# Output projection re-blocked by input pairs into four shared PSUM accumulators, with operand buffers swapped between layers and the unit order rearranged

A Trainium2 kernel in Tile, reviewed for correctness before it was run.

## The reference

~~~python
import math
import jax, jax.numpy as jnp
from jax import lax
import numpy as np
D_MODEL = 1024
BATCH = 1
SEQ = 256
DEPTH = 2
MEM_LEN = 256
HEAD_DIM = 64
EPS = 1e-6
A_WIDTH = D_MODEL // 2
A_HEADS = A_WIDTH // HEAD_DIM
MOBA_BLOCK = 256
MOBA_TOPK = 3
MOBA_QCHUNK = 64
B_HEADS = 4
B_VW = D_MODEL // 4
B_DV = B_VW // B_HEADS
B_DK = B_DV // 2
B_KW = B_HEADS * B_DK
GATE_RANK = 16
GATE_TEMP = 16.0
GLA_CHUNK = 64
M_WIDTH = D_MODEL // 4
M_HEADS = 4
M_DH = M_WIDTH // M_HEADS
IN_SPLITS = (A_WIDTH, A_WIDTH, A_WIDTH, A_WIDTH,
             B_KW, B_KW, B_VW, B_VW, GATE_RANK,
             M_WIDTH, M_WIDTH)
IN_PROJ = sum(IN_SPLITS)
kernel_name = "hymba_moba_gla_mem_hybrid"
def rms_norm(t, g):
    tf = t.astype(jnp.float32)
    y = tf * lax.rsqrt(jnp.mean(tf * tf, axis=-1, keepdims=True) + EPS)
    return (y * g.astype(jnp.float32)).astype(t.dtype)
def split_heads(t, n):
    b, s, w = t.shape
    return t.reshape(b, s, n, w // n).transpose(0, 2, 1, 3)
def merge_heads(t):
    b, h, s, d = t.shape
    return t.transpose(0, 2, 1, 3).reshape(b, s, h * d)
def alibi_slopes(n_heads):
    return jnp.asarray([2.0 ** (-8.0 * (i + 1) / n_heads) for i in range(n_heads)], jnp.float32)
def moba_attention(q, k, v):
    bsz, nh, s, d = q.shape
    nb = -(-s // MOBA_BLOCK)
    sp = nb * MOBA_BLOCK
    pad = ((0, 0), (0, 0), (0, sp - s), (0, 0))
    q, k, v = jnp.pad(q, pad), jnp.pad(k, pad), jnp.pad(v, pad)
    kb = k.reshape(bsz, nh, nb, MOBA_BLOCK, d)
    vb = v.reshape(bsz, nh, nb, MOBA_BLOCK, d)
    kmean = jnp.mean(kb.astype(jnp.float32), axis=3)
    slopes = alibi_slopes(nh)
    scale = d ** -0.5
    nsel = min(MOBA_TOPK, nb)
    n_qc = sp // MOBA_QCHUNK
    qc = q.reshape(bsz, nh, n_qc, MOBA_QCHUNK, d).transpose(2, 0, 1, 3, 4)
    blk_ar = jnp.arange(MOBA_BLOCK, dtype=jnp.int32)
    gather = jax.vmap(jax.vmap(lambda tb, ib: tb[ib]))
    def one_chunk(args):
        qi, c = args
        t0 = c * MOBA_QCHUNK
        qblk = t0 // MOBA_BLOCK
        pos_q = t0 + jnp.arange(MOBA_QCHUNK, dtype=jnp.int32)
        gate = jnp.einsum('bhqd,bhnd->bhqn', qi.astype(jnp.float32), kmean)
        past = jnp.arange(nb, dtype=jnp.int32) < qblk
        gate = jnp.where(past, gate, -jnp.inf)
        _, idx = lax.top_k(gate, nsel)
        valid = idx < qblk
        k_sel = gather(kb, idx)
        v_sel = gather(vb, idx)
        s_past = jnp.einsum('bhqd,bhqjsd->bhqjs', qi, k_sel,
                            preferred_element_type=jnp.float32) * scale
        pos_k_past = idx[..., None] * MOBA_BLOCK + blk_ar
        dist_past = (pos_q[None, None, :, None, None] - pos_k_past).astype(jnp.float32)
        s_past = s_past - slopes[None, :, None, None, None] * dist_past
        s_past = jnp.where(valid[..., None], s_past, -jnp.inf)
        k_own = lax.dynamic_slice_in_dim(kb, qblk, 1, axis=2)[:, :, 0]
        v_own = lax.dynamic_slice_in_dim(vb, qblk, 1, axis=2)[:, :, 0]
        pos_k_own = qblk * MOBA_BLOCK + blk_ar
        dist_own = (pos_q[:, None] - pos_k_own[None, :]).astype(jnp.float32)
        s_own = jnp.einsum('bhqd,bhsd->bhqs', qi, k_own,
                           preferred_element_type=jnp.float32) * scale
        s_own = s_own - slopes[None, :, None, None] * dist_own
        s_own = jnp.where(dist_own >= 0, s_own, -jnp.inf)
        logits = jnp.concatenate([s_past.reshape(bsz, nh, MOBA_QCHUNK, nsel * MOBA_BLOCK), s_own], -1)
        p = jax.nn.softmax(logits, axis=-1).astype(v.dtype)
        p_past = p[..., :nsel * MOBA_BLOCK].reshape(bsz, nh, MOBA_QCHUNK, nsel, MOBA_BLOCK)
        p_own = p[..., nsel * MOBA_BLOCK:]
        return (jnp.einsum('bhqjs,bhqjsd->bhqd', p_past, v_sel)
                + jnp.einsum('bhqs,bhsd->bhqd', p_own, v_own))
    out = lax.map(one_chunk, (qc, jnp.arange(n_qc, dtype=jnp.int32)))
    out = out.transpose(1, 2, 0, 3, 4).reshape(bsz, nh, sp, d)
    return out[:, :, :s]
def gla_attention(q, k, v, log_a):
    bsz, nh, s, dk = q.shape
    dv = v.shape[-1]
    nc = s // GLA_CHUNK
    def to_chunks(t):
        return t.astype(jnp.float32).reshape(bsz, nh, nc, GLA_CHUNK, t.shape[-1]).transpose(2, 0, 1, 3, 4)
    mask = jnp.tril(jnp.ones((GLA_CHUNK, GLA_CHUNK), dtype=bool))
    def step(state, inp):
        qc, kc, vc, gc = inp
        b = jnp.cumsum(gc, axis=-2)
        o_inter = jnp.einsum('bhcd,bhde->bhce', qc * jnp.exp(b), state)
        diff = b[:, :, :, None, :] - b[:, :, None, :, :]
        decay = jnp.exp(jnp.where(mask[None, None, :, :, None], diff, -jnp.inf))
        att = jnp.einsum('bhid,bhjd,bhijd->bhij', qc, kc, decay)
        o_intra = jnp.einsum('bhij,bhje->bhie', att, vc)
        b_last = b[:, :, -1:, :]
        new_state = (jnp.exp(b_last[:, :, 0, :, None]) * state
                     + jnp.einsum('bhcd,bhce->bhde', kc * jnp.exp(b_last - b), vc))
        return new_state, o_inter + o_intra
    state0 = jnp.zeros((bsz, nh, dk, dv), jnp.float32)
    _, out = lax.scan(step, state0, (to_chunks(q), to_chunks(k), to_chunks(v), to_chunks(log_a)))
    out = out.transpose(1, 2, 0, 3, 4).reshape(bsz, nh, s, dv)
    return out.astype(v.dtype)
def mem_attention(q, mk, mv):
    scale = q.shape[-1] ** -0.5
    logits = jnp.einsum('bhqd,bhmd->bhqm', q, mk, preferred_element_type=jnp.float32) * scale
    p = jax.nn.softmax(logits, axis=-1).astype(mv.dtype)
    return jnp.einsum('bhqm,bhmd->bhqd', p, mv)
def setup_inputs(seed: int = 0) -> dict:
    key = jax.random.key(seed)
    ks = jax.random.split(key, 16)
    f32 = jnp.float32
    def gain(k, shape):
        return 1.0 + 0.02 * jax.random.normal(k, shape, f32)
    return {
        "x": jax.random.normal(ks[0], (BATCH, SEQ, D_MODEL), f32),
        "mem": jax.random.normal(ks[1], (BATCH, MEM_LEN, D_MODEL), f32),
        "g_pre": gain(ks[2], (DEPTH, D_MODEL)),
        "w_in": jax.random.normal(ks[3], (DEPTH, D_MODEL, IN_PROJ), f32) * D_MODEL ** -0.5,
        "g_q_moba": gain(ks[4], (DEPTH, HEAD_DIM)),
        "g_k_moba": gain(ks[5], (DEPTH, HEAD_DIM)),
        "w_gate_up": jax.random.normal(ks[6], (DEPTH, GATE_RANK, B_KW), f32) * GATE_RANK ** -0.5,
        "b_gate_up": 0.1 * jax.random.normal(ks[7], (DEPTH, B_KW), f32),
        "g_gla_out": gain(ks[8], (DEPTH, B_DV)),
        "g_mem": gain(ks[9], (DEPTH, D_MODEL)),
        "w_mem_kv": jax.random.normal(ks[10], (DEPTH, D_MODEL, 2 * M_WIDTH), f32) * D_MODEL ** -0.5,
        "g_q_mem": gain(ks[11], (DEPTH, M_DH)),
        "g_k_mem": gain(ks[12], (DEPTH, M_DH)),
        "w_out": jax.random.normal(ks[13], (DEPTH, D_MODEL, D_MODEL), f32) * (D_MODEL * 2 * DEPTH) ** -0.5,
    }
def reference(x, mem, g_pre, w_in, g_q_moba, g_k_moba, w_gate_up, b_gate_up, g_gla_out,
              g_mem, w_mem_kv, g_q_mem, g_k_mem, w_out):
    split_idx = [int(i) for i in np.cumsum(IN_SPLITS)[:-1]]
    for l in range(DEPTH):
        h = rms_norm(x, g_pre[l])
        u = h @ w_in[l]
        (qa, ka, va, ga, qb, kb, vb, gb, rb, qm, gm) = jnp.split(u, split_idx, axis=-1)
        qa_h = rms_norm(split_heads(qa, A_HEADS), g_q_moba[l])
        ka_h = rms_norm(split_heads(ka, A_HEADS), g_k_moba[l])
        oa = merge_heads(moba_attention(qa_h, ka_h, split_heads(va, A_HEADS))) * jax.nn.silu(ga)
        z = rb @ w_gate_up[l] + b_gate_up[l]
        log_a = jax.nn.log_sigmoid(z.astype(jnp.float32)) / GATE_TEMP
        qb_h = split_heads(qb, B_HEADS) * (B_DK ** -0.5)
        ob = gla_attention(qb_h, split_heads(kb, B_HEADS), split_heads(vb, B_HEADS),
                           split_heads(log_a, B_HEADS))
        ob = merge_heads(rms_norm(ob, g_gla_out[l])) * jax.nn.silu(gb)
        mkv = rms_norm(mem, g_mem[l]) @ w_mem_kv[l]
        mk, mv = jnp.split(mkv, 2, axis=-1)
        qm_h = rms_norm(split_heads(qm, M_HEADS), g_q_mem[l])
        mk_h = rms_norm(split_heads(mk, M_HEADS), g_k_mem[l])
        om = merge_heads(mem_attention(qm_h, mk_h, split_heads(mv, M_HEADS))) * jax.nn.silu(gm)
        x = x + jnp.concatenate([oa, ob, om], axis=-1) @ w_out[l]
    return x
_drawn_inputs = setup_inputs
def setup_inputs(seed=0):
    import zlib
    import numpy as np
    out = dict(_drawn_inputs(seed))
    spreads = {}
    factors = {'mem': 2.72,
     'g_pre': 5.843,
     'g_q_moba': 8.0,
     'g_k_moba': 8.0,
     'w_gate_up': 2.781,
     'b_gate_up': 6.282,
     'g_gla_out': 8.0,
     'g_mem': 8.0,
     'g_q_mem': 8.0,
     'g_k_mem': 8.0}
    for name, (base, spread) in spreads.items():
        noise = np.random.default_rng([zlib.crc32(name.encode()), seed]).standard_normal(out[name].shape)
        drawn = base * np.exp(spread * noise) if base else spread * noise
        out[name] = __import__('jax').numpy.asarray(drawn.astype(out[name].dtype))
    for name, factor in factors.items():
        out[name] = (out[name] * factor).astype(out[name].dtype)
    return out
~~~

## The kernel before

This version passed the check below.

Parts that the change does not touch are left out, as marked.

~~~python
from contextlib import ExitStack
import numpy as np
import concourse.bass as bass
import concourse.tile as tile
from concourse import bacc, mybir
from concourse._compat import with_exitstack
from concourse.bass_utils import run_bass_kernel_spmd
F32 = mybir.dt.float32
F32R = mybir.dt.float32r
AF = mybir.ActivationFunctionType
ALU = mybir.AluOpType
AX = mybir.AxisListType.X
P = 128
L = 2
KT = 8
T = 256
EPS = 1e-6
NPRM = 23
LEVELS = (32, 16, 8, 4, 2, 1)
GRANULES = ("kq", "qa0", "ka0", "va0", "qm", "qa1", "ka1", "va1", "ga0", "ga1", "gb", "gm")
UNITS = (("ga0", "va0 va1", "qa0 ka0", "mk mv", "qm", "qa1", "ka1", "gm", "ga1", "gb"),
         ("mk mv", "qa0 ka0", "ga0", "qm", "qa1 ka1", "va0 va1", "gm", "ga1", "gb"))
KORD = ((6, 7, 1, 0, 2, 3, 4, 5), (7, 6, 0, 1, 2, 3, 4, 5))
PR = {'a0': 6, 'a1': 8, 'm': 9, 'v': 5, 'qk': 8, 'vr': 7, 'gla': 6, 'g': 7}
PAIRK = 0
SPLIT = 6
MEMPRIO = 6
WARM = 6
CHUNKS = ((0, 1), (1, 2), (2, 4), (4, 6), (6, 8))
LANDS = ((3600, 4300, 5000), (4600, 5200, 5600), (6100, 6800, 7500), (8200, 8900, 9600), (10300, 11000, 11700))
ENTER, LEAVE, CROSS = 89.0, 189.0, 60.0
SLACK, HOLD = 0.0, 700.0
C_ID = 0
C_MASK = 128
C_DIAG = 128 + 80
C_HEAD = C_DIAG + 32
N_CONST = C_HEAD + 4
class Plan:
    LAT = {"P": 200, "V": 160, "S": 185, "G": 180, "D": 2100.0}
    def __init__(self):
        self.free = dict.fromkeys(self.LAT, 0.0)
# ... lines 42 to 45 left out
        self.shape = "full"
    def spawn(self, gen, prio=0):
        self.ready.append(Task(gen, prio))
    def begin(self, t, eng):
        if eng != "P" or t.mode == "main":
            after, mode = t.after, "full"
        else:
            mode = t.mode
            after = t.after + SLACK + (HOLD if mode != "full" and self.shape == "full" else 0)
        s = max(after, self.free[eng])
        if eng == "P" and mode != self.shape:
            s += ENTER if self.shape == "full" else LEAVE if mode == "full" else CROSS
        return s
# ... lines 59 to 86 left out
    def step(self, t):
        while True:
# ... lines 89 to 93 left out
            if kind == "op":
# ... lines 95 to 99 left out
                return
            if kind == "wait":
                ev = req[1]
                if ev.time is None:
                    ev.waiters.append(t)
                    return
                t.value = ev.time
            elif kind == "acq":
                pool, n = req[1], req[2]
                if len(pool.slots) < n:
                    pool.waiters.append((t, n))
                    return
                t.value = pool.take(n)
# ... lines 113 to 115 left out
class Event:
    def __init__(self, plan):
        self.plan, self.time, self.waiters, self.data = plan, None, [], None
    def set(self, time, data=None):
        self.time, self.data = time, data
        for t in self.waiters:
# ... lines 122 to 124 left out
class Slots:
    def __init__(self, plan, slots):
        self.plan, self.slots, self.waiters = plan, [(0.0, i, s) for i, s in enumerate(slots)], []
    def take(self, n):
        self.slots.sort(key=lambda s: s[:2])
        got, self.slots = self.slots[:n], self.slots[n:]
        return got, max(g[0] for g in got)
    def release(self, got, time):
        self.slots += [(time, g[1], g[2]) for g in got]
        while self.waiters:
            w = min(self.waiters, key=lambda w: -w[0].base)
            if len(self.slots) < w[1]:
                return
            self.waiters.remove(w)
            w[0].value = self.take(w[1])
            self.plan.ready.append(w[0])
@with_exitstack
def trunk(ctx, tc, xp_d, memT_d, wvr_d, win_d, wmkv_d, wout_d, wup_d, cst_d, nb_d, out_d):
    nc = tc.nc
    cp = ctx.enter_context(tc.tile_pool(name="cp", bufs=1))
    sp = ctx.enter_context(tc.tile_pool(name="sp", bufs=1))
    psp = ctx.enter_context(tc.tile_pool(name="psp", bufs=1, space=bass.MemoryType.PSUM))
    V, S, G, TE = nc.vector, nc.scalar, nc.gpsimd, nc.tensor
    plan = Plan()
    uid = [0]
    def small(shape, nm):
        uid[0] += 1
        return sp.tile([P] + shape, F32, name="%s_%d" % (nm, uid[0]))
    def big(shape, nm, dt=F32, parts=P):
        return cp.tile([parts] + shape, dt, name=nm)
    def pool(n, make):
        return Slots(plan, [make(i) for i in range(n)])
    def ev():
        return Event(plan)
    xp = big([L * NPRM + KT * T], "xp")
    xT = xp[:, L * NPRM:].rearrange("p (k t) -> p k t", t=T)
    xh, xl = big([KT, T], "xh", F32R), big([KT, T], "xl", F32R)
    oh, ol = big([KT, T], "oh", F32R), big([KT, T], "ol", F32R)
    prm, cst = xp[:, :L * NPRM].rearrange("p (l n) -> p l n", n=NPRM), big([N_CONST], "cst")
    wup = big([L, P], "wup", parts=16)
    nb = big([8, T], "nb")
    ident = cst[:, C_ID:C_ID + P]
    ones, nhalf, rst = big([1], "ones"), big([8], "nhalf"), big([T], "rst")
    att = big([3, 4, P], "att")
    rect = att[:, 2]
    ad = att[:, 0:2].rearrange("p g h t -> p (g h) t")
    blk, epst = big([P], "blk", F32R), big([1], "epst")
    qsh, qsl = big([T], "qsh", F32R), big([T], "qsl", F32R)
    R_t = big([T], "R")
    vb_t, mv_t = (big([2, T], n) for n in ("vb", "mv"))
    z_t, a_t, b_t = (big([T], n) for n in ("z", "az", "b"))
    rT = a_t[0:16]
# ... lines 177 to 181 left out
    banks = Slots(plan, [psp.tile([P, 512], F32, name="bank%d" % i) for i in range(8)])
    raws = pool(3, lambda i: big([KT * 272], "raw%d" % i))
    whi, wlo = (big([2, KT * 272], n, F32R) for n in ("whi", "wlo"))
    sqp = pool(2, lambda i: big([2, T], "sq%d" % i))
    nhp = pool(2, lambda i: big([2, T], "nh%d" % i))
    qTp = pool(1, lambda i: (big([2, P], "qfT"), big([2, P], "qh", F32R), big([2, P], "ql", F32R)))
    kTp = pool(1, lambda i: (big([2, P], "kfT"), big([2, T], "kh", F32R), big([2, T], "kl", F32R)))
    qm_t = (None, big([2, T], "qmh", F32R), big([2, T], "qml", F32R))
    mk_t = (None, big([2, T], "mkh", F32R), big([2, T], "mkl", F32R))
    vap = pool(2, lambda i: big([2, T], "va%d" % i))
    gtp = pool(2, lambda i: big([2, T], "gt%d" % i))
    gap = pool(2, lambda i: big([2, T], "ga%d" % i))
    pep = pool(2, lambda i: big([2, 512], "pe%d" % i))
    ptsp = pool(2, lambda i: big([2, 512], "pts%d" % i))
    ofp = pool(2, lambda i: big([T], "of%d" % i))
    sqsp = pool(2, lambda i: big([T], "sqs%d" % i))
    elp = pool(2, lambda i: big([3, T], "el%d" % i))
    wzp = pool(2, lambda i: big([3 * P], "wz%d" % i))
    zlp = pool(2, lambda i: big([4, 3 * P], "zl%d" % i))
    def op(eng, cost, after=0.0, prio=None, table=None, mode="full"):
        return ("op", [(eng, cost)], after, prio, table, mode)
    def tiled(cost, after, prio=None, mode="64"):
        return op("P", cost, after, prio, None, mode)
    def vcost(n, rate=1.04):
        return 65 + rate * n
    def scost(n, psum=False, ptr=0):
        return (55 if psum else 95) + 0.83 * n + 93 * ptr
    def gcost(n, scalar=False):
        return 390 + 1.3 * n if scalar else 75 + 2.42 * n
    def copy(dst, src, n, psum, after, prio=None, scale=None, alts="SV"):
        costs = {"S": scost(n, psum, 0 if scale is None else 1),
                 "V": vcost(n, 1.04 if psum else 0.52) + (0 if scale is None else 60),
                 "G": gcost(n, True)}
        eng, t = yield ("op", [(e, costs[e]) for e in alts], after, prio, None, "full")
        if eng == "S":
            if scale is None:
                S.activation(dst, src, AF.Copy)
            else:
                S.activation(dst, src, AF.Copy, scale=scale)
        elif eng == "G":
            G.tensor_scalar(dst, src, 1.0 if scale is None else scale, 1.0, op0=ALU.mult, op1=ALU.mult)
        elif scale is None:
            V.tensor_copy(dst, src)
        else:
            V.tensor_scalar(dst, src, scale, None, op0=ALU.mult)
        return t
    def col(l, i, n=1):
        return prm[:, l, i:i + n]
    def sub(t, n):
        return t[:, :KT * n].rearrange("p (k n) -> p k n", n=n)
    seq = []
    for l in range(L):
        for n in ("vr kq " + " ".join(UNITS[l])).split():
            if n == "mk":
                seq.append((l, "mT", memT_d, T))
            seq.append((l, n, wvr_d[l], 272) if n == "vr" else (l, n, wmkv_d[l, ("mk", "mv").index(n)], T)
                       if n in ("mk", "mv") else (l, n, win_d[l, GRANULES.index(n)], T))
        seq += [(l, "o%d" % g, wout_d[l, g], T) for g in range(4)]
    wts = {(l, n): [ev() for _ in range(KT)] for l, n, _, _ in seq}
    worder = [(l, n) for l, n, _, _ in seq if n != "mT"]
    wrel = {k: [ev() for _ in range(4)] for k in worder}
    xev = [[ev() for _ in range(KT)] for _ in range(L + 1)]
    oev = [[ev() for _ in range(KT)] for _ in range(L)]
    mev = [[ev() for _ in range(KT)] for _ in range(L)]
    sq_ev = [ev() for _ in range(L)]
    rs_ev, R_ev, b_ev = ([ev() for _ in range(L)] for _ in range(3))
    mrs_ev = ev()
    mdone = [ev() for _ in range(L)]
    odone = [ev() for _ in range(L)]
    gated = {}
    done = {}
    fed = [0]
    def split_x(src, l, g0, hi, lo, k, t, prio):
        t1 = yield from copy(hi[:, k], src[:, k], T, False, t, prio, col(l, g0 + k), "SG")
        t2 = yield op("V", vcost(T) + 60, t1, prio)
        V.scalar_tensor_tensor(lo[:, k], src[:, k], col(l, g0 + k), hi[:, k].bitcast(F32),
                               op0=ALU.mult, op1=ALU.subtract)
        return t2
    def square_into(src, n, sqs, t, first, prio):
        got, t0 = yield ("acq", sqp, 1)
        sq = got[0][2]
        t = yield op("S", scost(n * T), max(t, t0), prio)
        S.activation(sq[:, :n], src, AF.Square)
        for j in range(n):
            if first and n == 2:
                if j == 0:
                    t = yield op("V", vcost(T), t, prio)
                    V.tensor_tensor(sqs, sq[:, 0], sq[:, 1], op=ALU.add)
            else:
                t = yield op("V", vcost(T), t, prio)
                V.tensor_tensor(sqs, sqs, sq[:, j], op=ALU.add)
        sqp.release(got, t)
        return t
    def start_loads():
        S.activation(warm, ones, AF.Exp)
# ... lines 277 to 322 left out
    def first_sq(t):
# ... lines 324 to 326 left out
        sq_ev[0].set(t, got)
    def split(i, l, nm, n, got, ts, parts=((0, 2), (2, 4), (4, 6), (6, 8))):
        raw = sub(got[0][2], n)
        wi = worder.index((l, nm))
        hi, lo = (sub(x[:, wi % 2], n) for x in (whi, wlo))
        done[l, nm] = (hi, lo)
        for a, b in parts:
# ... lines 334 to 337 left out
            prio = 9 if i <= fed[0] + 1 else SPLIT
            td = yield ("wait", ts[b - 1])
            t1 = yield op("S", scost((b - a) * n), max(t0, td), prio)
            S.activation(hi[:, cs], raw[:, cs], AF.Copy)
            t2 = yield op("V", vcost((b - a) * n), t1, prio)
            V.tensor_sub(lo[:, cs], raw[:, cs], hi[:, cs].bitcast(F32))
            for k in range(a, b):
                wts[l, nm][k].set(t2)
        raws.release(got, t2)
    def memsquares(raw, t, out):
        sq, t0 = yield ("acq", sqsp, 1)
        for c in range(4):
            t1 = yield from square_into(raw[:, 2 * c:2 * c + 2], 2, sq[0][2], max(t, t0), c == 0, 6)
        out.set(t1)
        plan.spawn(stats(sq, t1, mrs_ev, None), 6)
    def memsplit(l, got, t):
        raw = sub(got[0][2], T)
        ts = ev()
        if l == 0:
            plan.spawn(memsquares(raw, t, ts), 6)
        else:
            ts.set(0)
            td = yield ("wait", odone[l - 1])
            t = max(t, td)
        for k in range(KT):
            t1 = yield from split_x(raw, l, 8, oh, ol, k, t, MEMPRIO)
            mev[l][k].set(t1)
        t2 = yield ("wait", ts)
        raws.release(got, max(t1, t2))
    def stats(sq, t, out, Rout):
        got, t0 = yield ("acq", banks, 1)
        ps = got[0][2]
        t = yield op("P", 300, max(t, t0), 9)
        for tt in range(2):
            TE.matmul(ps[:, tt:tt + 1], lhsT=sq[0][2][:, tt * P:tt * P + P], rhs=ones, start=True, stop=True)
        sqsp.release(sq, t)
        v, e, r = (small([2], n) for n in ("vx", "evx", "rsx"))
        t = yield op("V", 80, t, 9)
        V.tensor_scalar(v, ps[:, 0:2], 1.0 / 1024, EPS, op0=ALU.mult, op1=ALU.add)
        banks.release(got, t)
        t1 = yield op("G", 1000, t, 9)
        G.tensor_tensor(r, v, nhalf[:, 0:2], op=ALU.pow)
        t = yield op("V", 80, t, 9)
        V.tensor_scalar(e, v, EPS, None, op0=ALU.mult)
        out.set(t1, (r, e))
        if Rout is not None:
            got, t0 = yield ("acq", banks, 1)
            tc_ = yield ("wait", cst_ev)
            ps = got[0][2]
            t = yield op("P", 430, max(t1, t0, tc_), 9)
            for tt in range(2):
                TE.matmul(ps[:, tt * P:tt * P + P], lhsT=r[:, tt:tt + 1].to_broadcast([P, P]), rhs=ident,
                          start=True, stop=True)
            t = yield op("V", vcost(T), t, 9)
            V.tensor_copy(R_t, ps[:, :T])
            banks.release(got, t)
            Rout.set(t)
    def headnorm(parts, e, after_read, prio=None):
        got, t0 = yield ("acq", sqp, 1)
        sq = got[0][2]
        t = t0
        for ps, a, t1 in parts:
            n = ps.shape[1]
            t2 = yield op("S", scost(n * T, True), max(t1, t0), prio)
            S.activation(sq[:, a:a + n], ps, AF.Square, scale=0.125)
            t = max(t, t2)
        ss, c = small([8], "ss"), small([8], "cc")
        t = yield op("V", vcost(512), t, prio)
        V.tensor_reduce(ss, sq.rearrange("p t (h d) -> p (t h) d", d=64), axis=AX, op=ALU.add)
        sqp.release(got, t)
        t = yield op("V", 90, t, prio)
        if e is None:
            V.tensor_scalar(ss, ss, EPS, None, op0=ALU.add)
        else:
            s2 = ss.rearrange("p (t h) -> p t h", t=2)
            V.tensor_tensor(s2, s2, e[:, :, None].to_broadcast([P, 2, 4]), op=ALU.add)
        t = yield op("G", 2100, t, prio)
        G.tensor_tensor(c, ss, nhalf, op=ALU.pow)
        got, t0 = yield ("acq", nhp, 1)
        t = max(t, t0)
        for ps, a, _ in parts:
            n = ps.shape[1]
            v = ps.rearrange("p t (h d) -> p (t h) d", d=64)
            t = yield op("V", vcost(n * T), t, prio)
            V.tensor_tensor(got[0][2][:, a:a + n].rearrange("p t (h d) -> p (t h) d", d=64), v,
                            c[:, 4 * a:4 * a + 4 * n, None].to_broadcast([P, 4 * n, 64]), op=ALU.mult)
        after_read(t)
        return got, t
    def transposed(nh, t, prio=None):
        n = nh[0][2]
# ... lines 428 to 431 left out
        for m in range(2):
            for tt in range(2):
                TE.transpose(ps[:, m, tt * P:tt * P + P], n[:, tt, m * P:m * P + P], ident)
        nhp.release(nh, t)
        return got, ps, t
    def vr_evac(l, got, t):
        tr = yield ("wait", rs_ev[l])
# ... lines 439 to 475 left out
    def kq_evac(l, got, t):
# ... lines 477 to 485 left out
        for h in range(4):
            t = yield op("G", gcost(T, True), t2)
            G.tensor_scalar(qbd[:, h], qf, cst[:, C_HEAD + h:C_HEAD + h + 1], 1.0, op0=ALU.mult, op1=ALU.mult)
        tb = yield ("wait", b_ev[l])
        yield from gla(l, t, t1, tb)
    def spread(w, n, t, out):
# ... lines 492 to 497 left out
        out.set(tz, got)
    def levels(l, i, tq, tk, tb, out):
        got, t0 = yield ("acq", elp, 1)
        el = got[0][2]
# ... lines 502 to 549 left out
    def level_acc(i, ps, t):
# ... lines 551 to 561 left out
        return t1
    def gla(l, tq, tk, tb):
        bc = b_t.rearrange("p (c t) -> p c t", t=64)
        kc = kf.rearrange("p (c t) -> p c t", t=64)
# ... lines 566 to 729 left out
    def gate_evac(l, nm, got, t, out):
# ... lines 731 to 745 left out
        sqp.release(hs, t)
        out.set(t, (slot[0][2], slot))
    def gb_evac(l, got, m, t):
        tr = yield ("wait", R_ev[l])
# ... lines 750 to 757 left out
        banks.release(got, t2)
        t = yield op("S", scost(T), t1, 10, table="exp")
        S.activation(g, g, AF.Tanh, scale=0.5)
        t = yield op("V", vcost(T), max(t, t2), 10)
        V.scalar_tensor_tensor(g2, g, 1.0, g2, op0=ALU.add, op1=ALU.mult)
        yield from put_o(l, g2, 4 + m, t, 10)
        gtp.release(gs, oev[l][4 + m].time)
    def put_o(l, src, k, t, prio=None):
        tm_ = yield ("wait", mdone[l])
        t = max(t, tm_)
        t1 = yield op("S", scost(T), t, prio)
        S.activation(oh[:, k], src, AF.Copy)
        t2 = yield op("V", vcost(T), t1, prio)
        V.tensor_sub(ol[:, k], src, oh[:, k].bitcast(F32))
        oev[l][k].set(t2)
    def attend(l, kind, pi, kt, qe, ke, ve, ge, last):
        tq = yield ("wait", qe)
        tk = yield ("wait", ke)
        i = pi % 2
        qf_, qh, ql = (x if x is None else x[:, i] for x in qe.data[0])
        kf_, kh, kl = (x if x is None else x[:, i] for x in ke.data[0])
        pes, t0 = yield ("acq", pep, 1)
        pe = pes[0][2]
        bk, t1 = yield ("acq", banks, 2)
        t = max(tq, tk, t0, t1)
        tp = [0, 0, 0, 0]
        if kind == "a":
            rng = [(0, 128), (128, 384)]
        else:
            rng = [(0, 256), (256, 512)]
        for qt, (a, b) in enumerate(rng):
            tx = yield tiled(214 if b - a == P else 360, t, None, "64r")
            qs = slice(0, P) if kind == "a" else slice(qt * P, qt * P + P)
            if b - a == P:
                prs = ((qf_, kf_),)
            else:
                prs = ((qh[:, qs], kh), (qh[:, qs], kl), (ql[:, qs], kh))
            for j, (x, y) in enumerate(prs):
                for hh in range(2):
                    ds = slice(64 * hh, 64 * hh + 64)
# ... lines 798 to 858 left out
        po = bk[0][2]
        t = yield tiled(640 if kind == "a" else 854, max(tv, t1, *tpt))
        for j in range(2):
            for hh in range(2):
                c = (i * 2 + hh) * 64
                q0 = P if (kind == "a" and j == 1) else 0
                TE.matmul(po[64 * hh:64 * hh + 64, q0:T], lhsT=vv[:, j, c:c + 64],
                          rhs=pt[:, hh, 256 * j:256 * j + T - q0], start=(j == 0), stop=(j == 1))
        ptsp.release(pts, t)
# ... lines 868 to 871 left out
        V.scalar_tensor_tensor(o, po[:, :T], 0.5, ge.data[0][:, i], op0=ALU.mult, op1=ALU.mult)
        banks.release(bk, t)
        yield from put_o(l, o, kt, t)
        ofp.release(os_, oev[l][kt].time)
        last[0] -= 1
        if last[0] == 0:
            for e, p_ in ((qe, qTp), (ke, kTp), (ve, vap), (ge, gap)):
                if e.data[1] is not None:
                    p_.release(e.data[1], oev[l][kt].time)
    def out_evac(l, g, m, ps, t, fin):
        xs = xT[:, 2 * g + m]
        t = yield op("V", vcost(T), t, 9)
        V.tensor_tensor(xs, xs, ps, op=ALU.add)
        fin(t, m)
        k = 2 * g + m
        if l + 1 == L:
            yield op("D", 800, t)
            nc.sync.dma_start(out_d[:, k], xs)
            return
        t1 = yield from split_x(xT, l + 1, 0, xh, xl, k, t, 9)
        xev[l + 1][k].set(t1)
        if k == 0:
            x_sq[l + 1], t0 = yield ("acq", sqsp, 1)
        sqs = x_sq[l + 1][0][2]
        if k == 0:
            t1 = yield op("S", scost(T), max(t, t0), 8)
            S.activation(sqs, xs, AF.Square)
        else:
            t1 = yield from square_into(xT[:, k:k + 1], 1, sqs, t, False, 8)
        x_n[l + 1] += 1
        if x_n[l + 1] == KT:
            sq_ev[l + 1].set(t1, x_sq[l + 1])
    x_sq, x_n = {}, [0] * (L + 1)
    def mms(ps, l, kind, w, act, k, m, first, lastk):
        (wh, wl), (ah, al) = w, act
        ms = slice(m * P, m * P + P)
        if kind == "t":
            prs = ((ah[:, k, ms], wh[:, k]), (ah[:, k, ms], wl[:, k]), (al[:, k, ms], wh[:, k]))
        else:
            prs = ((wh[:, k, ms], ah[:, k]), (wh[:, k, ms], al[:, k]), (wl[:, k, ms], ah[:, k]))
        for j, (a, b) in enumerate(prs):
            TE.matmul(ps, lhsT=a, rhs=b, start=(first and j == 0), stop=(lastk and j == 2))
    def mms2(ps, act, k, m, first, lastk):
        ah, al = act
        ms, ns = slice(m * P, m * P + P), slice(k * T, k * T + T)
        prs = ((ah[:, k, ms], whi[:, :, ns]), (ah[:, k, ms], wlo[:, :, ns]), (al[:, k, ms], whi[:, :, ns]))
        for j, (a, b) in enumerate(prs):
            TE.matmul(ps, lhsT=a, rhs=b, start=(first and j == 0), stop=(lastk and j == 2))
    def evac(l, nm, parts, rel, E):
        if nm in ("va0", "va1", "mv"):
            plan.spawn(val_evac(l, nm, parts, rel, E[nm]), PR["v"])
        else:
            plan.spawn(qk_evac(l, nm, parts, rel, E[nm], {"qa": col(l, 16), "qm": col(l, 18)}.get(nm[:2])),
                       PR["qk"])
        if nm == "ka0" or nm == "ka1":
            h = int(nm[2])
            last = [2]
            for i in range(2):
                plan.spawn(attend(l, "a", 2 * h + i, 2 * h + i, E["qa%d" % h], E["ka%d" % h],
                                  E["va%d" % h], E["ga%d" % h], last), PR["a%d" % h])
        if nm == "qm":
            last = [2]
            for i in range(2):
                plan.spawn(attend(l, "m", i, 6 + i, E["qm"], E["mk"], E["mv"], E["gm"], last), PR["m"])
    uses = {}
    def feed(l, nm, k, t):
        key = (l, nm, k // 2)
        uses[key] = uses.get(key, 0) + 1
        if uses[key] == 4:
            wrel[l, nm][k // 2].set(t)
    def main():
        yield op("P", 5400, 0.0, None, None, "main")
        for j in range(WARM):
            TE.matmul(banks.slots[7][2][:, 0:256], lhsT=zero[:, 0:128], rhs=zero, start=True, stop=True)
        idx = {(l, n): i for i, (l, n, _, _) in enumerate(seq)}
        for l in range(L):
            plan.spawn(start_stats(l), 9)
            E = {n: ev() for n in GRANULES + ("mk", "mv")}
            lasts = {}
            if l == 0:
                yield from first_unit()
            for unit in UNITS[l] if l == 0 else ("vr", "kq", *UNITS[l]):
                names = unit.split()
                nm = names[-1]
                fed[0] = idx[l, nm]
                kind = "f" if nm in ("kq", "ga0", "ga1", "gb", "gm") else "t"
                act, aev = ((oh, ol), mev[l]) if nm in ("mk", "mv") else ((xh, xl), xev[l])
                nbk = 2 if nm in ("vr", "gb") or len(names) == 2 else 1
                n = 272 if nm == "vr" else T
                bk, tb = yield ("acq", banks, nbk)
                t = 0
                order = [(k, m) for k in range(KT) for m in range(2)]
                if len(names) == 2:
                    order.sort(key=lambda o: (max(o[0], PAIRK), o[1]))
                elif nm != "vr":
                    order.sort(key=lambda o: o[1])
                ends = [0, 0]
                for k, m in order:
                    tw = 0
                    for x in names:
                        tx = yield ("wait", wts[l, x][k])
                        tw = max(tw, tx)
                    tx = yield ("wait", aev[k])
                    if len(names) == 2:
                        t = yield op("P", 680, max(tb, tw, tx), None, None, "main")
                        mms2(bk[m][2].rearrange("p (a n) -> p a n", a=2), act, k, m, k == 0, k == KT - 1)
                    else:
                        t = yield op("P", 360 * n / 256, max(tb, tw, tx), None, None, "main")
                        ps = bk[m][2][:, :n] if nbk == 2 else bk[0][2][:, m * T:m * T + T]
                        mms(ps, l, kind, done[l, nm], act, k, m, k == 0, k == KT - 1)
                    ends[m] = t
                    if nm == "gb" and k == KT - 1:
                        plan.spawn(gb_evac(l, [bk[m]], m, t), 10)
                    for x in names:
                        feed(l, x, k, t)
                if nm == "mv":
                    mdone[l].set(t)
                if nm == "vr":
                    plan.spawn(vr_evac(l, bk, t), PR["vr"])
                elif nm == "kq":
                    plan.spawn(kq_evac(l, bk, t), PR["gla"])
                elif nm == "gb":
                    pass
                elif nm[0] == "g":
                    plan.spawn(gate_evac(l, nm, bk, t, E[nm]), PR["g"])
                elif len(names) == 1:
                    evac(l, nm, [(bk[0][2].rearrange("p (a t) -> p a t", a=2), 0, t)],
                         lambda t, bk=bk: banks.release(bk, t), E)
                else:
                    reads = []
                    def rel(t, bk=bk, reads=reads):
                        reads.append(t)
                        if len(reads) == 2:
                            banks.release(bk, max(reads))
                    for x in names:
                        o = worder.index((l, x)) % 2 * T
                        evac(l, x, [(bk[m][2][:, None, o:o + T], m, ends[m]) for m in range(2)], rel, E)
            for g in range(4):
                nm = "o%d" % g
                fed[0] = idx[l, nm]
                bk, tb = yield ("acq", banks, 2)
                if g == 0:
                    order = [(k, m) for k in KORD[l] for m in range(2)]
                else:
                    order = [(k, m) for m in range(2) for k in KORD[l]]
                left = [2]
                def fin(t, m, bk=bk, left=left):
                    left[0] -= 1
                    if len(bk) == 2:
                        banks.release([bk[m]], t)
                    elif left[0] == 0:
                        banks.release(bk, t)
                for k, m in order:
                    tw = yield ("wait", wts[l, nm][k])
                    to = yield ("wait", oev[l][k])
                    w = done[l, nm]
                    t = yield op("P", 360, max(tb, tw, to), None, None, "main")
                    ps = bk[m][2][:, :T]
                    mms(ps, l, "f", w, (oh, ol), k, m, k == KORD[l][0], k == KORD[l][-1])
                    feed(l, nm, k, t)
                    if k == KORD[l][-1]:
                        plan.spawn(out_evac(l, g, m, ps, t, fin), 9)
            odone[l].set(t)
    def first_unit():
        fed[0] = 1
        bv, tb = yield ("acq", banks, 2)
        bq, tb = yield ("acq", banks, 2)
        for k in range(KT):
            for nm, kind, bk, n in (("vr", "t", bv, 272), ("kq", "f", bq, T)):
                for m in range(2):
                    tw = yield ("wait", wts[0, nm][k])
                    tx = yield ("wait", xev[0][k])
                    t = yield op("P", 360 * n / 256, max(tw, tx), None, None, "main")
                    mms(bk[m][2][:, :n], 0, kind, done[0, nm], (xh, xl), k, m, k == 0, k == KT - 1)
                    feed(0, nm, k, t)
                if k == KT - 1:
                    plan.spawn(*((vr_evac(0, bk, t), PR["vr"]) if nm == "vr" else (kq_evac(0, bk, t), PR["gla"])))
    def start_stats(l):
        t = yield ("wait", sq_ev[l])
        yield from stats(sq_ev[l].data, t, rs_ev[l], R_ev[l])
    def setup():
        t = prm_ready
        for l in range(L):
            for j in (16, 18):
                yield op("V", 140, 6000)
                V.scalar_tensor_tensor(col(l, j), col(l, j), -0.125 if j == 16 else 0.125, col(l, j + 1),
                                       op0=ALU.mult, op1=ALU.mult)
            yield op("V", 140, 6000)
            V.tensor_scalar(col(l, 22), col(l, 21), 0.5, None, op0=ALU.mult)
    prm_ready = 0
    zero, warm = ob[:, 0], big([1], "warm")
    with tc.manual_schedule():
        V.memset(zero, 0.0)
        V.memset(ones, 1.0)
        G.memset(nhalf, -0.5)
        G.memset(rst, 1.0)
        G.memset(rst.rearrange("p (c t) -> p c t", t=64)[:, :, 0:1], 0.0)
        G.memset(att[:, 0:2], 0.0)
        G.memset(acc, 0.0)
        G.memset(epst, EPS)
        G.memset(blk.bitcast(F32), 0.0)
        G.memset(blk[0:64, 0:64].bitcast(F32), 1.0)
        G.memset(blk[64:P, 64:P].bitcast(F32), 1.0)
        plan.free["G"] = 3500.0
        plan.free["V"] = 1000.0
        plan.free["S"] = 3600.0
        plan.free["D"] = 10500.0
        plan.spawn(loader(), 9)
        plan.spawn(setup(), 9)
        plan.spawn(main(), 0)
        plan.run()
def constants():
    c = np.zeros((P, N_CONST), np.float32)
    c[:, C_ID:C_ID + P] = np.eye(P)
    j = np.arange(P) % 32
    for i, s in enumerate((16, 8, 4, 2, 1)):
        n = np.arange(16) // s
        c[:, C_MASK + 16 * i:C_MASK + 16 * i + 16] = (
            (j[:, None] // (2 * s) == n[None, :]) & (j[:, None] % (2 * s) < s))
# ... lines 1091 to 1096 left out
    for h in range(8):
        nb[:, h] = np.where(d >= 0, d * np.float32(2.0 ** -(h + 1)), np.float32(1e30))
    return c, nb
def kernel(x, mem, g_pre, w_in, g_q_moba, g_k_moba, w_gate_up, b_gate_up, g_gla_out,
           g_mem, w_mem_kv, g_q_mem, g_k_mem, w_out):
    a = {n: np.asarray(v) for n, v in dict(
        x=x, mem=mem, g_pre=g_pre, w_in=w_in, g_q_moba=g_q_moba, g_k_moba=g_k_moba, w_gate_up=w_gate_up,
        b_gate_up=b_gate_up, g_gla_out=g_gla_out, g_mem=g_mem, w_mem_kv=w_mem_kv, g_q_mem=g_q_mem,
        g_k_mem=g_k_mem, w_out=w_out).items()}
    def fm(t):
        return np.ascontiguousarray(t[0].T.reshape(KT, P, T).transpose(1, 0, 2))
    def gran(w, cols):
        n = len(cols)
        return np.ascontiguousarray(w[:, cols].reshape(KT, P, n).transpose(1, 0, 2)).reshape(P, KT * n)
    r = np.arange
    where = {
        "kq": np.concatenate([r(2176, 2304), r(2048, 2176)]),
        "qa0": r(0, 256), "qa1": r(256, 512), "ka0": r(512, 768), "ka1": r(768, 1024),
        "va0": r(1024, 1280), "va1": r(1280, 1536), "ga0": r(1536, 1792), "ga1": r(1792, 2048),
        "gb": r(2560, 2816), "qm": r(2832, 3088), "gm": r(3088, 3344),
    }
    vr = np.concatenate([r(2304, 2560), r(2816, 2832)])
    wvr = np.stack([gran(a["w_in"][l], vr) for l in range(L)])
    win = np.stack([np.stack([gran(a["w_in"][l], where[n]) for n in GRANULES]) for l in range(L)])
    wmkv = np.stack([np.stack([gran(a["w_mem_kv"][l], r(T * i, T * i + T)) for i in range(2)]) for l in range(L)])
    wout = np.stack([np.stack([gran(a["w_out"][l], r(T * i, T * i + T)) for i in range(4)]) for l in range(L)])
    prm = np.zeros((P, L, NPRM), a["x"].dtype)
    for l in range(L):
        prm[:, l, 0:8] = a["g_pre"][l].reshape(KT, P).T
        prm[:, l, 8:16] = a["g_mem"][l].reshape(KT, P).T
        for i, n in enumerate(("g_q_moba", "g_k_moba", "g_q_mem", "g_k_mem")):
            prm[:, l, 16 + i] = np.tile(a[n][l], 2)
        prm[:, l, 20] = a["b_gate_up"][l]
        prm[:, l, 21] = np.tile(a["g_gla_out"][l], 2)
    wup = np.ascontiguousarray(a["w_gate_up"].transpose(1, 0, 2))
    cst, nb = constants()
    nc = bacc.Bacc("TRN2", target_bir_lowering=False, num_devices=1, dynamic_dma_scratch_size=1024)
    xp = np.concatenate([prm.reshape(P, L * NPRM), fm(a["x"]).reshape(P, KT * T)], axis=1)
    arrays = {"xp_dram": xp, "memT_dram": fm(a["mem"]), "wvr_dram": wvr, "win_dram": win,
              "wmkv_dram": wmkv, "wout_dram": wout, "wup_dram": wup, "cst_dram": cst,
              "nb_dram": nb}
    ins = [nc.dram_tensor(n, v.shape, mybir.dt.from_np(v.dtype), kind="ExternalInput").ap()
           for n, v in arrays.items()]
    out = nc.dram_tensor("out_0_dram", (P, KT, T), mybir.dt.from_np(a["x"].dtype), kind="ExternalOutput").ap()
# ... lines 1141 to 1143 left out
    o = res.results[0]["out_0_dram"]
    return np.ascontiguousarray(o.transpose(1, 0, 2).reshape(KT * P, T).T)[None]
~~~

## The change

The change lets the output projection start as soon as the first attention heads are done. Each `o` granule now holds the weight rows of one pair of inputs (`OPAIRS`) for all 1024 output columns, and four PSUM banks accumulate all eight output tiles at once. The roles of `xh/xl` and `oh/ol` alternate by layer, so the next layer's input and memory operands can be written while the current layer finishes. Layer 1 starts with `mk mv`, which does not need the new `x`, so the tensor engine stays busy while the statistics are computed.

~~~diff
--- before.py
+++ after.py
@@ -17,20 +17,21 @@
 EPS = 1e-6
 NPRM = 23
 LEVELS = (32, 16, 8, 4, 2, 1)
 GRANULES = ("kq", "qa0", "ka0", "va0", "qm", "qa1", "ka1", "va1", "ga0", "ga1", "gb", "gm")
-UNITS = (("ga0", "va0 va1", "qa0 ka0", "mk mv", "qm", "qa1", "ka1", "gm", "ga1", "gb"),
-         ("mk mv", "qa0 ka0", "ga0", "qm", "qa1 ka1", "va0 va1", "gm", "ga1", "gb"))
-KORD = ((6, 7, 1, 0, 2, 3, 4, 5), (7, 6, 0, 1, 2, 3, 4, 5))
+UNITS = (("ga0", "va0 va1", "qa0 ka0", "mk mv", "qm", "qa1 ka1", "gm", "ga1", "gb"),
+         ("mk mv", "vr", "kq", "qa0 ka0", "ga0", "qm", "va0 va1", "qa1 ka1", "gm", "ga1", "gb"))
+OPAIRS = ((0, 1), (6, 7), (2, 3), (4, 5))
+OBANKS = (0, 1, 3, 2)
 PR = {'a0': 6, 'a1': 8, 'm': 9, 'v': 5, 'qk': 8, 'vr': 7, 'gla': 6, 'g': 7}
 PAIRK = 0
 SPLIT = 6
 MEMPRIO = 6
 WARM = 6
 CHUNKS = ((0, 1), (1, 2), (2, 4), (4, 6), (6, 8))
 LANDS = ((3600, 4300, 5000), (4600, 5200, 5600), (6100, 6800, 7500), (8200, 8900, 9600), (10300, 11000, 11700))
 ENTER, LEAVE, CROSS = 89.0, 189.0, 60.0
-SLACK, HOLD = 0.0, 700.0
+SLACK, HOLD = 0.0, 0.0
 C_ID = 0
 C_MASK = 128
 C_DIAG = 128 + 80
 C_HEAD = C_DIAG + 32
@@ -157,10 +158,10 @@
     def ev():
         return Event(plan)
     xp = big([L * NPRM + KT * T], "xp")
     xT = xp[:, L * NPRM:].rearrange("p (k t) -> p k t", t=T)
-    xh, xl = big([KT, T], "xh", F32R), big([KT, T], "xl", F32R)
-    oh, ol = big([KT, T], "oh", F32R), big([KT, T], "ol", F32R)
+    xh, xl = big([KT + 1, T], "xh", F32R), big([KT, T], "xl", F32R)
+    oh, ol = big([KT + 1, T], "oh", F32R), big([KT, T], "ol", F32R)
     prm, cst = xp[:, :L * NPRM].rearrange("p (l n) -> p l n", n=NPRM), big([N_CONST], "cst")
     wup = big([L, P], "wup", parts=16)
     nb = big([8, T], "nb")
     ident = cst[:, C_ID:C_ID + P]
@@ -206,9 +207,9 @@
         return 65 + rate * n
     def scost(n, psum=False, ptr=0):
         return (55 if psum else 95) + 0.83 * n + 93 * ptr
     def gcost(n, scalar=False):
-        return 390 + 1.3 * n if scalar else 75 + 2.42 * n
+        return 330 + 1.3 * n if scalar else 75 + 2.42 * n
     def copy(dst, src, n, psum, after, prio=None, scale=None, alts="SV"):
         costs = {"S": scost(n, psum, 0 if scale is None else 1),
                  "V": vcost(n, 1.04 if psum else 0.52) + (0 if scale is None else 60),
                  "G": gcost(n, True)}
@@ -228,15 +229,19 @@
     def col(l, i, n=1):
         return prm[:, l, i:i + n]
     def sub(t, n):
         return t[:, :KT * n].rearrange("p (k n) -> p k n", n=n)
+    X = ((xh, xl), (oh, ol))
+    O = ((oh, ol), (xh, xl))
     seq = []
     for l in range(L):
-        for n in ("vr kq " + " ".join(UNITS[l])).split():
-            if n == "mk":
+        for n in (("vr kq " if l == 0 else "") + " ".join(UNITS[l])).split():
+            if n == "mk" and l == 0:
                 seq.append((l, "mT", memT_d, T))
             seq.append((l, n, wvr_d[l], 272) if n == "vr" else (l, n, wmkv_d[l, ("mk", "mv").index(n)], T)
                        if n in ("mk", "mv") else (l, n, win_d[l, GRANULES.index(n)], T))
+        if l + 1 < L:
+            seq.append((l + 1, "mT", memT_d, T))
         seq += [(l, "o%d" % g, wout_d[l, g], T) for g in range(4)]
     wts = {(l, n): [ev() for _ in range(KT)] for l, n, _, _ in seq}
     worder = [(l, n) for l, n, _, _ in seq if n != "mT"]
     wrel = {k: [ev() for _ in range(4)] for k in worder}
@@ -247,8 +252,9 @@
     rs_ev, R_ev, b_ev = ([ev() for _ in range(L)] for _ in range(3))
     mrs_ev = ev()
     mdone = [ev() for _ in range(L)]
     odone = [ev() for _ in range(L)]
+    indone = [ev() for _ in range(L)]
     gated = {}
     done = {}
     fed = [0]
     def split_x(src, l, g0, hi, lo, k, t, prio):
@@ -356,12 +362,12 @@
         if l == 0:
             plan.spawn(memsquares(raw, t, ts), 6)
         else:
             ts.set(0)
-            td = yield ("wait", odone[l - 1])
+            td = yield ("wait", indone[l - 1])
             t = max(t, td)
         for k in range(KT):
-            t1 = yield from split_x(raw, l, 8, oh, ol, k, t, MEMPRIO)
+            t1 = yield from split_x(raw, l, 8, *O[l], k, t, MEMPRIO)
             mev[l][k].set(t1)
         t2 = yield ("wait", ts)
         raws.release(got, max(t1, t2))
     def stats(sq, t, out, Rout):
@@ -410,9 +416,9 @@
             V.tensor_scalar(ss, ss, EPS, None, op0=ALU.add)
         else:
             s2 = ss.rearrange("p (t h) -> p t h", t=2)
             V.tensor_tensor(s2, s2, e[:, :, None].to_broadcast([P, 2, 4]), op=ALU.add)
-        t = yield op("G", 2100, t, prio)
+        t = yield op("G", 2000, t, prio)
         G.tensor_tensor(c, ss, nhalf, op=ALU.pow)
         got, t0 = yield ("acq", nhp, 1)
         t = max(t, t0)
         for ps, a, _ in parts:
@@ -765,11 +771,12 @@
     def put_o(l, src, k, t, prio=None):
         tm_ = yield ("wait", mdone[l])
         t = max(t, tm_)
         t1 = yield op("S", scost(T), t, prio)
-        S.activation(oh[:, k], src, AF.Copy)
+        hi, lo = O[l]
+        S.activation(hi[:, k], src, AF.Copy)
         t2 = yield op("V", vcost(T), t1, prio)
-        V.tensor_sub(ol[:, k], src, oh[:, k].bitcast(F32))
+        V.tensor_sub(lo[:, k], src, hi[:, k].bitcast(F32))
         oev[l][k].set(t2)
     def attend(l, kind, pi, kt, qe, ke, ve, ge, last):
         tq = yield ("wait", qe)
         tk = yield ("wait", ke)
@@ -877,30 +884,35 @@
         if last[0] == 0:
             for e, p_ in ((qe, qTp), (ke, kTp), (ve, vap), (ge, gap)):
                 if e.data[1] is not None:
                     p_.release(e.data[1], oev[l][kt].time)
-    def out_evac(l, g, m, ps, t, fin):
-        xs = xT[:, 2 * g + m]
-        t = yield op("V", vcost(T), t, 9)
+    def out_evac(l, b, bk, t):
+        xs = xT[:, 2 * b:2 * b + 2]
+        ps = bk[2].rearrange("p (a t) -> p a t", a=2)
+        if l + 1 == L:
+            for m in range(2):
+                t = yield op("V", vcost(T), t, 9)
+                V.tensor_tensor(xs[:, m], xs[:, m], ps[:, m], op=ALU.add)
+                yield op("D", 800, t)
+                nc.sync.dma_start(out_d[:, 2 * b + m], xs[:, m])
+            banks.release([bk], t)
+            return
+        t = yield op("V", vcost(2 * T), t, 9)
         V.tensor_tensor(xs, xs, ps, op=ALU.add)
-        fin(t, m)
-        k = 2 * g + m
-        if l + 1 == L:
-            yield op("D", 800, t)
-            nc.sync.dma_start(out_d[:, k], xs)
-            return
-        t1 = yield from split_x(xT, l + 1, 0, xh, xl, k, t, 9)
-        xev[l + 1][k].set(t1)
-        if k == 0:
+        banks.release([bk], t)
+        for k in (2 * b, 2 * b + 1):
+            td = 0
+            if k in OPAIRS[-1]:
+                td = yield ("wait", odone[l])
+            t1 = yield from split_x(xT, l + 1, 0, *X[l + 1], k, max(t, td), 9)
+            xev[l + 1][k].set(t1)
+        if not x_n[l + 1]:
             x_sq[l + 1], t0 = yield ("acq", sqsp, 1)
-        sqs = x_sq[l + 1][0][2]
-        if k == 0:
-            t1 = yield op("S", scost(T), max(t, t0), 8)
-            S.activation(sqs, xs, AF.Square)
-        else:
-            t1 = yield from square_into(xT[:, k:k + 1], 1, sqs, t, False, 8)
+            t = max(t, t0)
         x_n[l + 1] += 1
-        if x_n[l + 1] == KT:
+        last = x_n[l + 1] == 4
+        t1 = yield from square_into(xs, 2, x_sq[l + 1][0][2], t, x_n[l + 1] == 1, 8)
+        if last:
             sq_ev[l + 1].set(t1, x_sq[l + 1])
     x_sq, x_n = {}, [0] * (L + 1)
     def mms(ps, l, kind, w, act, k, m, first, lastk):
         (wh, wl), (ah, al) = w, act
@@ -946,25 +958,22 @@
         idx = {(l, n): i for i, (l, n, _, _) in enumerate(seq)}
         for l in range(L):
             plan.spawn(start_stats(l), 9)
             E = {n: ev() for n in GRANULES + ("mk", "mv")}
-            lasts = {}
             if l == 0:
                 yield from first_unit()
-            for unit in UNITS[l] if l == 0 else ("vr", "kq", *UNITS[l]):
+            for unit in UNITS[l]:
                 names = unit.split()
                 nm = names[-1]
                 fed[0] = idx[l, nm]
                 kind = "f" if nm in ("kq", "ga0", "ga1", "gb", "gm") else "t"
-                act, aev = ((oh, ol), mev[l]) if nm in ("mk", "mv") else ((xh, xl), xev[l])
+                act, aev = (O[l], mev[l]) if nm in ("mk", "mv") else (X[l], xev[l])
                 nbk = 2 if nm in ("vr", "gb") or len(names) == 2 else 1
                 n = 272 if nm == "vr" else T
                 bk, tb = yield ("acq", banks, nbk)
                 t = 0
                 order = [(k, m) for k in range(KT) for m in range(2)]
-                if len(names) == 2:
-                    order.sort(key=lambda o: (max(o[0], PAIRK), o[1]))
-                elif nm != "vr":
+                if len(names) == 1 and nm != "vr":
                     order.sort(key=lambda o: o[1])
                 ends = [0, 0]
                 for k, m in order:
                     tw = 0
@@ -990,9 +999,9 @@
                     plan.spawn(vr_evac(l, bk, t), PR["vr"])
                 elif nm == "kq":
                     plan.spawn(kq_evac(l, bk, t), PR["gla"])
                 elif nm == "gb":
-                    pass
+                    indone[l].set(t)
                 elif nm[0] == "g":
                     plan.spawn(gate_evac(l, nm, bk, t, E[nm]), PR["g"])
                 elif len(names) == 1:
                     evac(l, nm, [(bk[0][2].rearrange("p (a t) -> p a t", a=2), 0, t)],
@@ -1005,34 +1014,39 @@
                             banks.release(bk, max(reads))
                     for x in names:
                         o = worder.index((l, x)) % 2 * T
                         evac(l, x, [(bk[m][2][:, None, o:o + T], m, ends[m]) for m in range(2)], rel, E)
+            acc_b = []
+            for b in range(4):
+                bk, tb = yield ("acq", banks, 1)
+                acc_b.append((bk[0], tb))
             for g in range(4):
                 nm = "o%d" % g
                 fed[0] = idx[l, nm]
-                bk, tb = yield ("acq", banks, 2)
-                if g == 0:
-                    order = [(k, m) for k in KORD[l] for m in range(2)]
-                else:
-                    order = [(k, m) for m in range(2) for k in KORD[l]]
-                left = [2]
-                def fin(t, m, bk=bk, left=left):
-                    left[0] -= 1
-                    if len(bk) == 2:
-                        banks.release([bk[m]], t)
-                    elif left[0] == 0:
-                        banks.release(bk, t)
-                for k, m in order:
-                    tw = yield ("wait", wts[l, nm][k])
+                ah, al = O[l]
+                order = [(i, m) for i in range(2) for m in range(8)]
+                if g == 3:
+                    order.sort(key=lambda o: (OBANKS.index(o[1] // 2), o[1] % 2))
+                for i, m in order:
+                    k, blk_ = OPAIRS[g][i], 4 * i + m // 2
+                    tw = yield ("wait", wts[l, nm][blk_])
                     to = yield ("wait", oev[l][k])
-                    w = done[l, nm]
+                    wh, wl = done[l, nm]
+                    bk, tb = acc_b[m // 2]
                     t = yield op("P", 360, max(tb, tw, to), None, None, "main")
-                    ps = bk[m][2][:, :T]
-                    mms(ps, l, "f", w, (oh, ol), k, m, k == KORD[l][0], k == KORD[l][-1])
-                    feed(l, nm, k, t)
-                    if k == KORD[l][-1]:
-                        plan.spawn(out_evac(l, g, m, ps, t, fin), 9)
-            odone[l].set(t)
+                    ms = slice(m % 2 * P, m % 2 * P + P)
+                    first, last = g == 0 and i == 0 and m % 2 == 0, g == 3 and i == 1
+                    for j, (x, y) in enumerate(((wh, ah), (wh, al), (wl, ah))):
+                        if first and j == 0:
+                            TE.matmul(bk[2], lhsT=x[:, blk_, ms], rhs=y[:, k::KT - k], start=True, stop=False)
+                        else:
+                            TE.matmul(bk[2][:, m % 2 * T:m % 2 * T + T], lhsT=x[:, blk_, ms], rhs=y[:, k],
+                                      start=False, stop=(last and m % 2 == 1 and j == 2))
+                    feed(l, nm, blk_, t)
+                    if last and m % 2:
+                        if (i, m) == order[-1]:
+                            odone[l].set(t)
+                        plan.spawn(out_evac(l, m // 2, bk, t), 9)
     def first_unit():
         fed[0] = 1
         bv, tb = yield ("acq", banks, 2)
         bq, tb = yield ("acq", banks, 2)
@@ -1041,9 +1055,9 @@
                 for m in range(2):
                     tw = yield ("wait", wts[0, nm][k])
                     tx = yield ("wait", xev[0][k])
                     t = yield op("P", 360 * n / 256, max(tw, tx), None, None, "main")
-                    mms(bk[m][2][:, :n], 0, kind, done[0, nm], (xh, xl), k, m, k == 0, k == KT - 1)
+                    mms(bk[m][2][:, :n], 0, kind, done[0, nm], X[0], k, m, k == 0, k == KT - 1)
                     feed(0, nm, k, t)
                 if k == KT - 1:
                     plan.spawn(*((vr_evac(0, bk, t), PR["vr"]) if nm == "vr" else (kq_evac(0, bk, t), PR["gla"])))
     def start_stats(l):
@@ -1062,8 +1076,10 @@
     zero, warm = ob[:, 0], big([1], "warm")
     with tc.manual_schedule():
         V.memset(zero, 0.0)
         V.memset(ones, 1.0)
+        V.memset(xh[:, KT].bitcast(F32), 0.0)
+        V.memset(oh[:, KT].bitcast(F32), 0.0)
         G.memset(nhalf, -0.5)
         G.memset(rst, 1.0)
         G.memset(rst.rearrange("p (c t) -> p c t", t=64)[:, :, 0:1], 0.0)
         G.memset(att[:, 0:2], 0.0)
@@ -1118,9 +1134,10 @@
     vr = np.concatenate([r(2304, 2560), r(2816, 2832)])
     wvr = np.stack([gran(a["w_in"][l], vr) for l in range(L)])
     win = np.stack([np.stack([gran(a["w_in"][l], where[n]) for n in GRANULES]) for l in range(L)])
     wmkv = np.stack([np.stack([gran(a["w_mem_kv"][l], r(T * i, T * i + T)) for i in range(2)]) for l in range(L)])
-    wout = np.stack([np.stack([gran(a["w_out"][l], r(T * i, T * i + T)) for i in range(4)]) for l in range(L)])
+    wout = np.ascontiguousarray(np.stack([np.stack([a["w_out"][l].reshape(KT, P, 8 * P)[list(ks)].transpose(
+        1, 0, 2).reshape(P, KT * T) for ks in OPAIRS]) for l in range(L)]))
     prm = np.zeros((P, L, NPRM), a["x"].dtype)
     for l in range(L):
         prm[:, l, 0:8] = a["g_pre"][l].reshape(KT, P).T
         prm[:, l, 8:16] = a["g_mem"][l].reshape(KT, P).T
~~~

## The check

The check is the build for the chip, then a run in the instruction-level simulator with its race detector on. The run must end, and the outputs must be finite and agree with the reference within bounds. The ways it can end:

A. it passes
B. a data race: two accesses to the same memory (SBUF, PSUM or DRAM) that nothing orders, a PSUM bank conflict among them
C. a semaphore race: a wait that different increments can meet, or an increment or clear that is not ordered with a wait and can change what the wait sees
D. deadlock or hang: instructions wait on each other for ever, whether the build finds the cycle, the simulator stops, or the run times out
E. NaN or inf turns up in an output or on the way
F. wrong values: finite, but they differ from the reference by more than the check allows
G. a read of memory that was never written or still holds another tile's data, or an access out of bounds
H. the build refuses the kernel: no space, an operand or instruction that the hardware rules do not allow, or a check of the builder such as low-precision accumulation
I. the chip stops the program with an error

## The review, before the run

**Weight layout: safe.** `wout` becomes `(P, 2, 1024)` per granule. Viewed as eight blocks of 256, block `4 * i + m // 2` with columns `m % 2 * P` is input `OPAIRS[g][i]`, output tile `m`. Each block is used by two `m`, so `feed` counts four per part.

**Accumulators: safe.** Each bank holds two output tiles. Two `start=True` groups interleaved in one bank and quadrant would clear each other's written bits (the Trainium skill, "PSUM — Partial Sum Buffer").
- The code starts once per bank, over all 512 columns, with `rhs=y[:, k::KT - k]`.
- For k = 0 this is `0::8` on nine slices, so slices 0 and 8.
- Slice 8 is zeroed by `V.memset(xh[:, KT]...)` and `V.memset(oh[:, KT]...)`. The right half therefore gets exact zeros with its bits set, and every later matmul adds.
- The left half never gets its own stop. The old `po` group already stops on a sub-range.
- A 3-D `rhs` goes to a 2-D `out`, where `mms2` rearranges `ps` to match. A strict builder could refuse this. 512 columns fit one bank.

**Swapped buffers: safe.**
- Layer 1's memory goes into `xh/xl` after `indone[0]`, set after `gb`, the last reader of `X[0]`.
- `put_o` still waits for `mdone[l]`.
- `out_evac` writes `oh/ol` while `o3` runs, but `o3` reads only k = 4, 5. Bank 2, which writes those, comes last in `OBANKS`, and its split waits for `odone[l]`.
- Single buffers such as `mk_t`, `mv_t` and `vb_t` are rewritten only after main has waited for every `oev` of layer 0.

**Square sums: probably safe.** `x_n` now rises before `square_into`, so `sq_ev` relies on the last starter finishing last. All four use priority 8 and pass through `sqp`, S and V in the same order, so the order should hold. The `acq` of `sqsp` cannot be split if a slot is free.

**Banks: probably safe.** Main holds four of eight while waiting for `oev`. The others have four. `attend` takes its two together. Two attends fit. The bank use of `gla` is not shown.

**Space.** The zero slices add 2 KiB per partition. The visible tiles total about 205 KiB of 224, with `dynamic_dma_scratch_size=1024`, and a few tiles are not shown. It should fit, narrowly.

**Least trusted: the split of `vr` in layer 1.** `vr` has index 21 in `worder`, so it overwrites `mk` (19) in `whi/wlo`.
- `vr` is packed at 272 columns per k, `mk` at 256. The first `vr` part covers columns 0–543, but `mk` k = 2 starts at 512.
- If the wait on `wrel` (lines not shown) asks only for the same-numbered part, the S copy becomes ready about 200 ns after k = 1 ends. Main's k = 2, m = 0 goes first, but k = 2, m = 1 is planned 680 ns after k = 1 ends.
- The copy would then be issued before that matmul, which would read `vr` weights. Tile would order the accesses as issued, so no race would show, only wrong memory keys.
- Before the change, `vr` overwrote `o2`, which ran m-major. The one matmul needed was always issued first, so the earlier pass does not prove the wait correct. A wait that counts bytes, or covers all parts, closes this.
- The reverse case, `qa0` over `vr`, is safe because T-packed columns lie at or before the same k.

**Others.** Pairs stay adjacent in `worder`. `mT` for layer 1 holds a raw slot only until `gb`, whose weights come earlier in `seq`. Event waits keep issue order, and Tile adds the semaphores.

Every visible dependence closes; the packing overlap is the main open doubt.

A 0.51, B 0.02, C 0.01, D 0.06, E 0.02, F 0.24, G 0.02, H 0.11, I 0.01

Forecast: A

## The result

The version gave wrong values.

~~~text
output 0 (1, 256, 1024): relative error 2.600e-01 (under 2e-2 is asked for); farthest at (0, 235, 329): -20.66742706298828 for 15.771146774291992
~~~

## The repair

A later version passed the same check. Against the failing version:

~~~diff
--- before.py
+++ after.py
@@ -335,18 +335,21 @@
         raw = sub(got[0][2], n)
         wi = worder.index((l, nm))
         hi, lo = (sub(x[:, wi % 2], n) for x in (whi, wlo))
         done[l, nm] = (hi, lo)
         for a, b in parts:
             cs = slice(a, b)
             t0 = 0
             if wi >= 2:
                 t0 = yield ("wait", wrel[worder[wi - 2]][a // 2])
+                if n > T:
+                    t1 = yield ("wait", wrel[worder[wi - 2]][min(a // 2 + 1, 3)])
+                    t0 = max(t0, t1)
             prio = 9 if i <= fed[0] + 1 else SPLIT
             td = yield ("wait", ts[b - 1])
             t1 = yield op("S", scost((b - a) * n), max(t0, td), prio)
             S.activation(hi[:, cs], raw[:, cs], AF.Copy)
             t2 = yield op("V", vcost((b - a) * n), t1, prio)
             V.tensor_sub(lo[:, cs], raw[:, cs], hi[:, cs].bitcast(F32))
             for k in range(a, b):
                 wts[l, nm][k].set(t2)
         raws.release(got, t2)
~~~

## Why

The fault is a release rule in `split` that counts by `k`, while the two granules sharing a slot are packed at different pitches.

**The sharing.** `sub(x[:, wi % 2], n)` lays a granule out as eight blocks of `n` columns from column 0. In the new order `worder` holds layer 0 at 0 to 18, then layer 1 `mk` 19, `mv` 20, `vr` 21. So `vr` overwrites `mk` in slot 1. `mk` has a pitch of 256 and `vr` has 272.

**The overlap.** The wait was only for `wrel[worder[wi - 2]][a // 2]`, the part with the same number.

| `vr` part | columns written | `mk` columns not yet released |
|---|---|---|
| k 0–1 | 0–543 | k = 2, first 32 |
| k 2–3 | 544–1087 | k = 4, first 64 |
| k 4–5 | 1088–1631 | k = 6, first 96 |
| k 6–7 | 1632–2175 | none |

**The order of events.**
1. Main runs the `mk mv` pair k-major, with m inside.
2. After k = 1, m = 1, `feed` counts the fourth use and sets part 0.
3. The `vr` copy on S is now ready if its load has landed, at priority 9, because `vr` follows `mv` in `seq`.
4. Matmul groups are planned 680 ns apart, so k = 2, m = 1 can easily come after that copy.
5. `mms2` streams all 256 columns, `whi[:, :, ns]`, for each m. It therefore multiplies some `vr` weights in place of `mk` weights.

Parts 1 and 2 can go the same way at k = 4 and k = 6. Some layer 1 memory key projections then come out finite but wrong, in columns 0–95 at most, which are head 0 and half of head 1; the per-head norm can then rescale the rest of head 1. Memory attention has no causal mask, and `w_out` spreads an error over every output column. The reported position therefore does not point back at the source. Accesses follow the emitted order, so they are ordered and no race is reported.

**Why the earlier version passed.** There `vr` was 19 and overwrote `o2` (17). `o2` ran m-major, and its m = 1 matmuls read only columns 128–255 of each block. The overlap reaches at most column 95 of a block, and the m = 0 pass had finished with that half. The faulty wait was already there. Moving `vr` behind `mk mv` in `UNITS[1]` made it matter.

**The repair.** Under `if n > T:` the split also waits for `wrel[worder[wi - 2]][min(a // 2 + 1, 3)]`. `vr` part 0 then waits for `mk` parts 0 and 1, part 1 for 1 and 2, part 2 for 2 and 3, and part 3 for 3. That covers every overlapping column in the table. The line `t0 = max(t0, t1)` carries the later time into the plan. This is a cure: the overwrite is now emitted after the last read of the bytes it covers. It cannot block main, since main needs `vr` only after `mk mv` is finished.

The repair changes nothing else. The one-start banks with the zero ninth slice, `OPAIRS`, the swapped buffers and the square-sum count all pass as written and play no part in the fault.

**Not settled.** The scheduler's selection lines are left out, so the evidence does not show which of the three overlaps were hit, or at which m. Nor does it trace the value -20.66742706298828.

## On a chip

Yes, a chip would compute wrong memory keys as well. The overwrite is emitted before a matmul that still needs the old weights, and the engines are held to that order, so correct synchronisation delivers the wrong bytes. This rests on the code; no chip run is shown.

## The review in hindsight

The review found the cause but chose another letter. Under "Least trusted" it named `vr` over `mk`, the 272 against 256 pitch, columns 512–543, the 680 ns gap and the absence of a race. It also saw why the earlier pass proved nothing.

The step that went wrong is "Every visible dependence closes; the packing overlap is the main open doubt", followed by `Forecast: A`. It let an unseen wait be the right one: "A wait that counts bytes, or covers all parts, closes this."

The wait itself was left out, so its form could not be read. Visible lines still weighed against that hope. `wrel = {k: [ev() for _ in range(4)] for k in worder}` and `key = (l, nm, k // 2)` release by `k` alone, so nothing visible counts bytes. `split` walks `parts=((0, 2), (2, 4), (4, 6), (6, 8))`, the same four pieces, which makes a wait for the same-numbered part the natural reading. A wait for all four on every granule would leave the four events without a purpose.

With the timing already worked out, F deserved the largest share.

## What to carry to other kernels

When a buffer is refilled piece by piece under per-piece release events, compare the byte range of each new piece with the old pieces it covers, because equal piece numbers mean equal bytes only at equal pitch. When a change reorders the work, list again which item follows which in every slot, and check how the old item's reader walks its columns. Here a pass under the old order came from the neighbour's reading pattern and said nothing about the wait.
